# A change to a kernel

A Trainium2 kernel in Tile. Each change is traced through the code before it is run; then its result is given, and at the end why.

## The inputs

From the reference program:

~~~python
D_MODEL = 1024
BATCH = 1
SEQ = 512
DEPTH = 2
N_MIXERS = 2
EXPAND = 2
D_INNER = EXPAND * D_MODEL
HEAD_SIZE = 64
N_HEADS = D_INNER // HEAD_SIZE
LORA_DECAY = 64
LORA_A = 64
LORA_V = 32
N_LERP = 6
CONV_WIDTH = 3
N_RWKV = (DEPTH + 1) // 2
N_CONV = DEPTH // 2
RMS_EPS = 1e-6
GN_EPS = 64e-5
L2_EPS = 1e-12
DEPTH_2 = 1
CHUNK = 64
CONV_DIM = D_MODEL // 2
CONV_WIDTH_2 = 31
N_HEADS_2 = 8
HEAD_DIM = 64
ATT_DIM = N_HEADS_2 * HEAD_DIM
QBLOCK = 128
D_FF = ((8 * D_MODEL + 3 * 256 - 1) // (3 * 256)) * 256
EPS = 1e-6
IN_COLS = 2 * CONV_DIM + 3 * ATT_DIM + 2 * D_MODEL
_drawn_inputs = setup_inputs
def setup_inputs(seed=0):
    out = dict(first_inputs(seed))
    for name, value in second_inputs(seed + 1).items():
        if name != "x":
            out[name + "_2"] = value
    return out
def setup_inputs(seed=0):
    import zlib
    import numpy as np
    out = dict(_drawn_inputs(seed))
    spreads = {}
    factors = {'a_w1': 3.381,
     'a_w2': 3.38,
     'a_lnw': 3.843,
     'a_lnb': 3.817,
     'conv_ln_b_2': 5.103,
     'b_conv_branch_2': 2.964,
     'b_norm': 3.903}
    for name, (base, spread) in spreads.items():
        noise = np.random.default_rng([zlib.crc32(name.encode()), seed]).standard_normal(out[name].shape)
        drawn = base * np.exp(spread * noise) if base else spread * noise
        out[name] = __import__('jax').numpy.asarray(drawn.astype(out[name].dtype))
    for name, factor in factors.items():
        out[name] = (out[name] * factor).astype(out[name].dtype)
    return out
~~~

## The kernel

This version passes the check below. Parts that the changes do not touch are left out, as marked.

~~~python
from contextlib import ExitStack
from functools import partial
import concourse.bass as bass
import concourse.tile as tile
from concourse import mybir
from concourse._compat import with_exitstack
F32 = mybir.dt.float32
F32R = mybir.dt.float32r
I32 = mybir.dt.int32
AF = mybir.ActivationFunctionType
ALU = mybir.AluOpType
AX = mybir.AxisListType
PSUM = bass.MemoryType.PSUM
DRAM = bass.MemoryType.DRAM
P = 128
T = 512
NT = T // P
# ... lines 18 to 21 left out
C = 64
NC = T // C
# ... lines 24 to 30 left out
class Products:
# ... lines 32 to 34 left out
    def bank(self, name="b"):
# ... lines 36 to 49 left out
    def high(self, raw, nk, n, pool):
        hi = pool.tile([P, 1024], F32R, tag="wh", name="wh")
        copy = self.nc.scalar.copy(out=hi[:, :n], in_=raw[:, :n])
# ... lines 53 to 72 left out
    def feat_group(self, ws, x, late=()):
        nc = self.nc
        xh, xl = x
        late = list(late)
# ... lines 77 to 87 left out
    def dense_tok(self, pss, src, x, nk, done, tail=1, ahead=(), prep=None):
# ... lines 89 to 92 left out
        def mm(w, c, k, t):
            wh, wl = w
            kk = 2 * c + k
            s, e = kk == 0, kk == nk - 1
            th, tl = (z[kk][:, t * P:(t + 1) * P] for z in (xh, xl))
            nc.tensor.matmul(pss[t], th, wh[:, k, :], start=s, stop=False)
            nc.tensor.matmul(pss[t], th, wl[:, k, :], start=False, stop=False)
            nc.tensor.matmul(pss[t], tl, wh[:, k, :], start=False, stop=e)
# ... lines 101 to 119 left out
        for f, done in enumerate((first, finish)):
# ... lines 121 to 125 left out
def two_block_kernel(ctx, tc, A, out):
# ... lines 127 to 133 left out
    wraw = ctx.enter_context(tc.tile_pool(name="wraw", bufs=2))
    whl = ctx.enter_context(tc.tile_pool(name="whl", bufs=2))
    small = ctx.enter_context(tc.tile_pool(name="small", bufs=2))
    dram = ctx.enter_context(tc.tile_pool(name="dram", bufs=1, space=DRAM))
    rc = ctx.enter_context(tc.tile_pool(name="rc", bufs=1))
# ... lines 139 to 142 left out
    def split(hi, lo, src):
        copy = nc.scalar.copy(out=hi, in_=src)
# ... lines 145 to 168 left out
    ident = ctile([P, P], "ident")
# ... lines 170 to 211 left out
    with ExitStack() as rk_ctx:
        kept = rk_ctx.enter_context(tc.tile_pool(name="kept", bufs=1))
        first_ctx = rk_ctx.enter_context(ExitStack())
        hid = first_ctx.enter_context(tc.tile_pool(name="hid", bufs=1, side="right"))
# ... lines 216 to 232 left out
        kz = rk_ctx.enter_context(tc.tile_pool(name="kz", bufs=1))
        for name, shape in (("sums", [P, KI // 2, 2, NC, 2]), ("pcl", [P, KI // 2, 2, NC])):
            sconst[name] = kz.tile(shape, F32, tag=name, name=name)
        iv = rk_ctx.enter_context(tc.tile_pool(name="iv", bufs=1))
        shared = dict(xg=[], VU=[])
# ... lines 238 to 241 left out
def pre_phase(nc, tc, A, E):
    pack, col, cols, slot, power, hid = (E[k] for k in ("pack", "col", "cols", "slot", "power", "hid"))
    wraw, whl, small, ident, ones, x_v = (E[k] for k in ("wraw", "whl", "small", "ident", "ones", "x_v"))
# ... lines 245 to 251 left out
    with ExitStack() as s:
        hp = s.enter_context(tc.tile_pool(name="hp", bufs=1))
# ... lines 254 to 298 left out
        def value_out(f, pss):
            def done(t):
                st = hid.tile([P, T], F32, tag="N", name="vst", bufs=2)
# ... lines 302 to 309 left out
        def start():
            wv = value_weights(0)
            F, H, W, X, B, r = {}, {}, {}, {}, {}, {}
# ... lines 313 to 318 left out
            def mm(t, c, passes):
                for k in range(2):
                    for p in passes:
                        a, b = ((0, 0), (1, 0), (0, 1))[p]
                        kk = 2 * c + k
# ... lines 324 to 341 left out
            done = value_out(0, pss)
# ... lines 343 to 399 left out
        class Hidden:
# ... lines 401 to 412 left out
            def end(self):
# ... lines 414 to 478 left out
HEADS = (slice(0, 64), slice(64, 128))
def own(p, c):
    return (c + p) % 2
# ... lines 482 to 484 left out
    def op(self, eng, cost, fn, pri, key, deps=(), use=(), new=(), dma=0.0, mode=None):
        self.append(dict(eng=eng, cost=cost, fn=fn, pri=pri, key=key, deps=deps, use=use, new=new, dma=dma, mode=mode,
                         j=key[0]))
def emit_ops(nc, tc, ops, bufs):
    ET = mybir.EngineType
    order = list_schedule(ops, bufs)
    with tc.manual_schedule(engines={ET.PE, ET.DVE, ET.Activation, ET.Pool, ET.SP}):
        for o in order:
            o["fn"]()
INVERSE = dict(Nq=2, dn=1, X32=1, xtmp=1, Xd=1, X64=2, XT=1, FT=1)
def inverse(nc, E, L, q, pm, deps=()):
    iv, nD, shared = E["iv"], E["nD"], E["shared"]
    rmask, xone = (E["sconst"][k] for k in ("rmask", "xone"))
    S = shared[q] = {}
    op, pri = L.op, 20 if q == 0 else q - 0.5
    def K(*a):
        return (q,) + a
    if "FT" not in shared:
        shared["FT"] = iv.tile([P, 17, 32], F32, tag="FT", name="FT")
        nc.gpsimd.memset(shared["FT"], 0.0)
    FT = shared["FT"]
# ... lines 506 to 510 left out
    def n_diag(h):
        def go():
            N = S["N"].rearrange("p j hd cp c -> p (j hd cp) c")[64 * h + 32:64 * h + 64]
            nc.scalar.copy(out=N[:, :, 0:32], in_=N[:, :, 32:64])
        return go
    def dn(p):
        def go():
            if p == 0:
                S["dn"] = iv.tile([P, 2, 32, 32], F32, tag="dn", name="dn")
            src = S["N"][:, p].rearrange("p hd cp c -> p c (hd cp)")[:, 0:32, :]
            nc.vector.transpose(out=S["dn"][:, p].rearrange("p i (u g) -> p i u g", g=4),
                                in_=src.rearrange("p c (u o) -> p c u o", o=1).to_broadcast([P, 32, 8, 4]))
# ... lines 523 to 525 left out
        nc.scalar.copy(out=S["X32"].rearrange("p j c r -> p j (c r)"),
                       in_=over(xone.rearrange("p c r -> p (c r)"), 2))
# ... lines 528 to 531 left out
        def go():
            if i == 31:
                S["xtmp"] = iv.tile([P, 2, 80], F32, tag="xtmp", name="xtmp")
            w, c = 8 - i // 4, i // 4
            nc.vector.tensor_tensor(out=tmp(i),
                                    in0=S["dn"][:, :, i:i + 1, 0:i].to_broadcast([P, 2, w, i]),
                                    in1=S["X32"][:, :, c:, i:i + 1].to_broadcast([P, 2, w, i]), op=ALU.mult)
        return go
    def x_sub(i):
        def go():
            X = S["X32"][:, :, i // 4:, 0:i]
            nc.vector.tensor_tensor(out=X, in0=X, in1=tmp(i), op=ALU.subtract)
# ... lines 544 to 558 left out
        def go():
            if p == 0:
                S["Xd"] = iv.tile([P, 2, 8, 32], F32, tag="Xd", name="Xd")
            nc.vector.transpose(out=S["Xd"][:, p].rearrange("p u (c g) -> p c u g", g=4),
                                in_=S["X32"][:, p].rearrange("p c (u g) -> p c u g", g=4))
        return go
    def place(b):
        def go():
            if b == 0:
                S["X64"] = iv.tile([P, 16, C], F32, tag="X64", name="X64", bufs=2)
                S["X"] = S["X64"].rearrange("p (j hd cp) c -> p j hd cp c", j=2, hd=2)
            nc.scalar.activation(out=S["X64"][:, :, 32 * b:32 * b + 32],
                                 in_=S["Xd"].rearrange("p j u c -> p (j u) c"), func=AF.Copy,
                                 scale=rmask[:, b:b + 1])
        return go
    def xt():
        S["XT"] = iv.tile([P, 16, 32], F32, tag="XT", name="XT")
        nc.vector.transpose(out=S["XT"], in_=S["X64"][:, :, 0:32])
    def mm16(lhs, rhs, name):
        ps = pm.tile([P, 16, 32], F32, tag="m", name=name)
        for u in range(16):
            for pa in HEADS:
# ... lines 581 to 583 left out
    def ft_mm():
        N = S["N"].rearrange("p j hd cp c -> p (j hd cp) c")
# ... lines 586 to 588 left out
    def h_mm():
        flat = FT.rearrange("p u r -> p (u r)")
        S["ps_h"] = mm16(lambda pa, u: flat[pa, 32 * u:32 * u + 64], S["X64"][:, :, 32:64], "ps_h")
    def h_out(h):
        def go():
            r = slice(64 * h, 64 * h + 32)
            nc.scalar.activation(out=S["X64"][r, :, 32:64], in_=S["ps_h"][r], func=AF.Copy, scale=-1.0)
        return go
    for p in range(2):
        op("DVE", 0.43, xd(p), pri + 0.1, K("xd", p), prev, ["X32"] + (["Xd"] if p else []), [] if p else ["Xd"])
    for b in range(2):
        op("ACT", 0.6, place(b), pri + 0.1, K("place", b), [K("xd", 0), K("xd", 1)],
           ["Xd"] + (["X64"] if b else []), [] if b else ["X64"])
    op("DVE", 0.69, xt, pri + 0.1, K("xt"), [K("place", 0)], ["X64"], ["XT"])
    op("PE", 0.9, ft_mm, pri + 0.1, K("ft_mm"), [K("xt")], ["Nq", "XT"], ["m"], mode="q")
    op("ACT", 0.6, ft, pri + 0.1, K("ft"), [K("ft_mm")], [("m", "ft_mm")], ["FT"])
    op("PE", 0.9, h_mm, pri + 0.1, K("h_mm"), [K("ft"), K("place", 1)], ["FT", "X64"], ["m"], mode="q")
    for h in range(2):
        op("ACT", 0.6, h_out(h), pri + 0.1, K("h_out", h), [K("h_mm")], [("m", "h_mm"), "X64"])
def v_rows(nc, vD, t, j):
# ... lines 609 to 617 stand in the diff
        def go():
            if k == 0:
                xg.append(rc.tile([P, KD, T], F32R, tag="s2", name="xg_hi"))
                xg.append(rc.tile([P, KD, T], F32R, tag="s3", name="xg_lo"))
            nc.sync.dma_start(out=xg[1][:, k, :].bitcast(F32), in_=xgD[:, k, :])
        return go
    def xg_hi(k):
        def go():
            nc.scalar.copy(out=xg[0][:, k, :], in_=xg[1][:, k, :].bitcast(F32))
        return go
    def xg_lo(k):
        def go():
            nc.vector.tensor_tensor(out=xg[1][:, k, :], in0=xg[1][:, k, :].bitcast(F32),
                                    in1=xg[0][:, k, :].bitcast(F32), op=ALU.subtract)
        return go
    for k in range(KD):
        L.op("SP", 0.2, ld_xg(k), pri, (key, "ld_xg", k), deps, dma=1.2)
        L.op("ACT", 0.62, xg_hi(k), pri, (key, "xg_hi", k), [(key, "ld_xg", k)])
        L.op("DVE", 0.69, xg_lo(k), pri, (key, "xg_lo", k), [(key, "xg_hi", k)])
def first_loads(nc, L, E):
    S, kz, iv = E["shared"][0], E["kz"], E["iv"]
    def ld(tag, src, p, bufs):
        def go():
# ... lines 641 to 658 stand in the diff
    gate_input(nc, L, E, 200, [(15, "dense", 7)], 30.5)
def chunk_phase(nc, tc, A, E):
    col, xr, xk, hidw, hida, wraw, whl, hid, kz, kbD, zrD, nD, l2lo = (
        E[k] for k in ("col", "xr", "xk", "hidw", "hida", "wraw", "whl", "hid", "kz", "kbD", "zrD", "nD", "l2lo"))
    gmask = E["sconst"]["gmask"]
    reset, hind, rkind, half, sums, pcl = (E["sconst"][k] for k in ("reset", "hind", "rkind", "half", "sums", "pcl"))
    l2 = E["low_rank"]
    L = Ops()
    op = L.op
    with ExitStack() as s:
# ... lines 669 to 673 left out
        bufs1 = dict(sg=2, dec=2, inv=1, tha=1, kmod=2, kap=1, ksq=1, kap_p=1, rkp=1, rt=2, N=2)
        def st(shape, name):
            return sc.tile(shape, F32, tag=name, name=name, bufs=bufs1[name])
        def chunks(t):
            return t.rearrange("p (c s) -> p c s", s=C)
        def build(j):
# ... lines 680 to 684 left out
            def K(*a):
                return (j,) + a
# ... lines 687 to 690 left out
            for eng, cost, step, pri, key, deps, use, new in (
                    ("SP", 0.3, "load", j - 1.4, K("ld_l2"), [], [], ["l2r"]),
                    ("ACT", 0.31, "high", j - 0.5, K("l2h"), [K("ld_l2")], ["l2r"], ["l2h"]),
                    ("DVE", 0.33, "low", j - 0.5, K("l2l"), [K("l2h")], ["l2r", "l2h"], ["l2l"])):
                op(eng, cost if j else 0.0, partial(l2[step], S, j) if j else (lambda: None), pri, key, deps, use, new,
                   dma=0.7 if j else 0.0)
            def lora(i, x):
                def go():
                    ps = pl.tile([P, T], F32, tag="l", name=f"ps_l{i}")
                    nc.tensor.matmul(ps, S["lh"][:, i, :], x, start=True, stop=False)
                    nc.tensor.matmul(ps, l2lo[:, i, :], x, start=False, stop=True)
                    S[f"l{i}"] = chunks(ps)
                return go
            for i, x in enumerate((hidw, hida)):
                op("PE", 0.46, lora(i, x), j - 0.1 + 0.02 * i, K("lora", i), [K("l2l")], ["l2h", "l2l"], ["l"],
                   mode="w")
# ... lines 707 to 743 left out
                def go():
                    raw = S["raw", which] = wraw.tile([P, 1024], F32, tag="wr", name="wr")
                    nc.sync.dma_start(out=raw.rearrange("p (k f) -> p k f", k=KD),
                                      in_=A["a_w_in"][0, which][:, f0:f0 + P].rearrange("(k p) f -> p k f", p=P))
                return go
            def w_hi(which):
                def go():
                    S["wh", which] = whl.tile([P, 1024], F32R, tag="wh", name="wh")
                    nc.scalar.copy(out=S["wh", which], in_=S["raw", which])
                return go
            def w_lo(which, hf):
                def go():
                    if hf == 0:
                        S["wl", which] = whl.tile([P, 1024], F32R, tag="wl", name="wl")
                    sl = slice(T * hf, T * hf + T)
                    nc.vector.tensor_tensor(out=S["wl", which][:, sl], in0=S["raw", which][:, sl],
                                            in1=S["wh", which][:, sl].bitcast(F32), op=ALU.subtract)
                return go
            def dense(which, x, k):
# ... lines 763 to 771 left out
            for o, which, x in ((0, 1, xk), (1, 0, xr)):
# ... lines 773 to 776 left out
                def go(f):
                    return (lambda: None) if early else f
                op("SP", 0.0 if early else 0.2, go(ld_w(which)), p0 - 1.3, K("ld_w", which), new=["wr"],
                   dma=0.0 if early else 2.5)
# ... lines 781 to 814 left out
                nc.vector.tensor_tensor(out=blocks(S["KB"], mine), in0=pairs(S["kap_p"]), in1=pairs(S["inv"]),
                                        op=ALU.mult)
            op("DVE", 0.69, kb_b, j + 0.55, K("kb_b"), [K("kap_p"), K("inv"), K("kb_k")], ["inv", "kap_p", "KB"])
            def kb_k():
                S["KB"] = kz.tile([P, 1024], F32, tag="KB", name="KB", bufs=2)
                nc.vector.tensor_tensor(out=blocks(S["KB"], other), in0=pairs(S["kmod"]), in1=pairs(S["inv"]),
                                        op=ALU.mult)
            op("DVE", 0.69, kb_k, j + 0.52, K("kb_k"), [K("kmod"), K("inv")], ["kmod", "inv"], ["KB"])
            def zr_z():
                S["ZR"] = kz.tile([P, 1024], F32, tag="ZR", name="ZR", bufs=4)
                nc.vector.tensor_tensor(out=blocks(S["ZR"], mine), in0=pairs(S["kap"]), in1=pairs(S["dec"][:, :, 0:C]),
                                        op=ALU.mult)
            op("DVE", 0.69, zr_z, j + 0.53, K("zr_z"), [K("kap"), K("dec")], ["kap", "dec"], ["ZR"])
            def zr_r():
                nc.vector.tensor_tensor(out=blocks(S["ZR"], other), in0=pairs(rv()), in1=pairs(S["dec"][:, :, 1:]),
                                        op=ALU.mult)
# ... lines 831 to 850 left out
            def n_scale():
                rt = S["rt"].rearrange("p cp (hd o) -> p hd cp o", o=1).to_broadcast([P, 2, NT, C])
                nc.vector.tensor_tensor(out=S["N"], in0=S["N"], in1=rt, op=ALU.mult)
            op("DVE", 0.69, n_scale, j + 1.4, K("n_scale"), [K("n_mask"), K("sums")], ["N", "rt"])
            def store(src, dst):
                def go():
                    t = S[src]
                    nc.sync.dma_start(out=dst[j], in_=t if src != "N" else t.rearrange("p hd cp f -> p (hd cp f)"))
                return go
            op("SP", 0.2, store("KB", kbD), j + 0.9, K("st_kb"), [K("kb_b")], ["KB"], dma=2.5)
            op("SP", 0.2, store("ZR", zrD), j + 1.2, K("st_zr"), [K("zr_r")], ["ZR"], dma=2.5)
            op("SP", 0.2, store("N", nD), j + 1.5, K("st_n"), [K("n_scale")], ["N"], dma=1.3)
            def sums_mm():
                ps = S["ps_s"] = pn.tile([P, 2, NC, 2], F32, tag="s", name="ps_s")
                for c in range(NC):
                    u = own(p, c)
                    nc.tensor.matmul(ps[HEADS[u], 0, c // 2, :], S["ksq"][:, c, :], hind, start=True, stop=True,
                                     skip_group_check=True)
                    nc.tensor.matmul(ps[HEADS[1 - u], 1, c, :], S["rkp"][:, c, :], rkind[:, j, :], start=True,
                                     stop=True, skip_group_check=True)
            op("PE", 1.0, sums_mm, j + 1.31, K("sums_mm"), [K("ksq"), K("rkp")], ["ksq", "rkp"], ["s"], mode="h")
            def sums_out():
                rt = S["rt"] = st([P, NT, 2], "rt")
# ... lines 874 to 876 left out
                for h in range(2):
                    c0 = (h + p) % 2
                    nc.vector.tensor_copy(out=sums[HEADS[h], q, 1, 1 - c0::2, :], in_=S["ps_s"][HEADS[h], 1, 1 - c0::2, :])
                    nc.vector.tensor_copy(out=sums[HEADS[h], q, 0, c0::2, :], in_=rt[HEADS[h]])
            op("DVE", 1.0, sums_out, j + 1.35, K("sums"), [K("sums_mm")], ["s"], ["rt"])
        for j in range(KI):
            build(j)
        inverse(nc, E, L, 0, pm, [(j, "st_n") for j in range(2)])
        first_loads(nc, L, E)
        emit_ops(nc, tc, L, dict(l=2, k=2, s=1, n=1, wr=2, wh=2, wl=2, KB=2, ZR=4, m=1, **bufs1, **INVERSE))
def scan_phase(nc, tc, A, E):
    col, ident, mhalf, vD, xgD, yD, sgD, kbD, zrD, nD, rc, kz, wraw, whl = (
        E[k] for k in ("col", "ident", "mhalf", "vD", "xgD", "yD", "sgD", "kbD", "zrD", "nD", "rc", "kz", "wraw", "whl"))
    gmask, sums, pcl = (E["sconst"][k] for k in ("gmask", "sums", "pcl"))
    L = Ops()
    op = L.op
    Q = KI // 2
    with ExitStack() as s:
        sc = s.enter_context(tc.tile_pool(name="sc2", bufs=1))
        pd = s.enter_context(tc.tile_pool(name="pd", bufs=1, space=PSUM))
        pm = s.enter_context(tc.tile_pool(name="pm", bufs=3, space=PSUM))
        pc = s.enter_context(tc.tile_pool(name="pc", bufs=1, space=PSUM))
        def st(shape, name, bufs=1, dt=F32):
# ... lines 900 to 909 stand in the diff
            S = E["shared"][q]
            def K(*a):
                return (q,) + a
            def G(p):
                g = (2 * q + p) % 4
                return gs[g // 2][:, g % 2 * 2048:g % 2 * 2048 + 2048].rearrange("p (hd c s f) -> p hd c s f", hd=2,
                                                                                c=NC, s=2)
            def ld(tag, src, p, bufs):
                def go():
                    S[tag, p] = kz.tile([P, 1024], F32, tag=tag, name=tag, bufs=bufs)
                    nc.sync.dma_start(out=S[tag, p], in_=src[2 * q + p])
                return go
            def chunked(t):
                return t.rearrange("p (c s f) -> p c s f", c=NC, s=2)
            def ld_v(p):
                def go():
                    S["VU", p] = Vs[(2 * q + p) % 4]
                    v_rows(nc, vD, S["VU", p], 2 * q + p)
                return go
            def ld_vn():
                S["V"] = st([P, NC, 2, C], "V")
                for p in range(2):
                    v_rows(nc, vD, S["V"], 2 * q + p)
            loaded = q == 0
            if loaded:
                for p in range(2):
                    S["VU", p] = Vs[p]
            for p in range(0 if loaded else 2):
# ... lines 938 to 944 stand in the diff
                    ps = [pm.tile([P, 4, 2, C], F32, tag="m", name=f"ps_g{hd}") for hd in range(2)]
                    S["gps", p, b] = ps
                    kb, zr = chunked(S["KB", p]), chunked(S["ZR", p])
                    for c in range(4 * b, 4 * b + 4):
                        for slot in range(2):
                            for hd in range(2):
                                nc.tensor.matmul(ps[hd][HEADS[slot], c % 4, :, :], kb[HEADS[hd], c, slot, :],
                                                 zr[HEADS[hd], c, :, :], start=True, stop=True, skip_group_check=True)
                return go
            def mask(p, b, hd):
                def go():
                    m = gmask[:, 2 * C * p:2 * C * p + 4 * C]
                    nc.vector.tensor_tensor(
                        out=G(p)[:, hd, 4 * b:4 * b + 4, :, :].rearrange("p (a b) s f -> p a (b s f)", b=2),
                        in0=S["gps", p, b][hd].rearrange("p (a b) s f -> p a (b s f)", b=2), in1=over(m, 2),
                        op=ALU.mult)
                return go
            def kbt(p, b):
                def go():
                    ps = S["ps_t", p, b] = pm.tile([P, 4, P], F32, tag="m", name="ps_t")
                    for i in range(4):
                        nc.tensor.transpose(ps[:, i, :], chunked(S["KB", p])[:, 4 * b + i, :, :], ident)
                return go
            def kbt_out(p, b):
                def go():
                    if b == 0:
                        S["KBT", p] = st([P, NC, P], "KBT", 4)
                    nc.scalar.copy(out=S["KBT", p][:, 4 * b:4 * b + 4, :], in_=S["ps_t", p, b])
                return go
            for p in range(2):
                for b in range(2):
                    op("PE", 0.9, gram(p, b), q + 0.01 * (2 * p + b), K("gram", p, b),
                       [], [] if loaded else [("KB", "ld_kb", p), ("ZR", "ld_zr", p)],
                       ["m", "m"] + ([] if b else ["G"]), mode="q")
                    for hd in range(2):
                        op("DVE", 0.69, mask(p, b, hd), q + 0.01 * (2 * p + b), K("mask", p, b, hd),
                           [K("gram", p, b)], [("m", "gram", p, b), ("G", "gram", p, 0)])
            for p in range(2):
                for b in range(2):
                    op("PE", 0.44, kbt(p, b), q + 0.5, K("kbt", p, b), [K("gram", p, 1)], [] if loaded else [("KB", "ld_kb", p)],
                       ["m"] + ([] if b else ["KBT"]), mode="w")
                    op("ACT", 0.59, kbt_out(p, b), q + 0.5, K("KBT", p, b), [K("kbt", p, b)],
                       [("m", "kbt", p, b), ("KBT", "kbt", p, 0)])
            def mm(out, lhs, rhs, start=False):
                nc.tensor.matmul(out, lhs, rhs, start=start, stop=True, skip_group_check=True)
            def each(c):
                for hd in range(2):
                    for p in range(2):
                        yield hd, p, HEADS[own(p, c)], HEADS[1 - own(p, c)]
            def wy(pa, hd, c, y):
                return S["WY"][pa, hd, 2 * (c % 4) + y, :]
            def v_mm(c):
                def go():
# ... lines 998 to 1006 stand in the diff
                    for hd, p, u, v in each(c):
                        i, pa = (1 - own(p, c), v) if y else (own(p, c), u)
                        mm(wy(pa, hd, c, y), chunked(S["ZR", p])[HEADS[hd], c, i, :], S["St", c - 1][HEADS[hd], p, :])
                return go
            def wn(c):
                def go():
                    S["Wn"] = st([P, 2, C], "Wn", 2)
                    nc.scalar.activation(out=S["Wn"], in_=S["WY"][:, :, 2 * (c % 4), :], func=AF.Copy, scale=-1.0)
                return go
            def s_old(c):
# ... lines 1017 to 1046 stand in the diff
                    S["St", c] = st([P, 2, C], "St", 2)
# ... lines 1048 to 1057 stand in the diff
                    if b == 0:
                        S["Y"] = st([P, NC, 2, C], "Y", 2)
                    nc.scalar.copy(out=S["Y"][:, 4 * b:4 * b + 4, :, :].rearrange("p c hd f -> p hd c f"),
                                   in_=S["WY"][:, :, 1::2, :])
                return go
            zs = [] if loaded else [("ZR", "ld_zr", p) for p in range(2)]
            gg = [("G", "gram", p, 0) for p in range(2)]
            kk = [("KBT", "kbt", p, 0) for p in range(2)]
            vv = [] if loaded else [("VU", "ld_v", p) for p in range(2)]
            for c in range(NC):
                e = q - 100 + c / 8
# ... lines 1069 to 1104 stand in the diff
                    if b == 0:
                        S["mu"], S["var"], S["r"] = (st([P, 2, 8], n, 2) for n in ("mu", "var", "r"))
                    mu = S["mu"][:, b, :]
                    nc.vector.tensor_reduce(out=mu, in_=heads_of("Y", b), axis=AX.X, op=ALU.add)
                    nc.vector.tensor_scalar(out=mu, in0=mu, scalar1=-1.0 / 64, scalar2=None, op0=ALU.mult)
                return go
            def heads_of(n, b):
                return S[n][:, 4 * b:4 * b + 4, :, :].rearrange("p c hd f -> p (c hd) f")
            def var(b, u):
                def go():
                    scr = st([P, C], "scr")
                    nc.scalar.activation(out=scr, in_=heads_of("Y", b)[:, u, :], func=AF.Square,
                                         bias=S["mu"][:, b, u:u + 1], accum_out=S["var"][:, b, u:u + 1])
                return go
            def gn(b):
                def go():
                    v, r, mu = (S[n][:, b, :] for n in ("var", "r", "mu"))
                    nc.gpsimd.tensor_scalar(out=v, in0=v, scalar1=1.0 / 64, scalar2=64e-5, op0=ALU.mult, op1=ALU.add)
                    nc.gpsimd.tensor_tensor(out=r, in0=v, in1=mhalf[:, 0:1].to_broadcast([P, 8]), op=ALU.pow)
                    nc.gpsimd.tensor_tensor(out=mu, in0=mu, in1=r, op=ALU.mult)
                return go
            def scale(b, u):
                def go():
                    y = heads_of("Y", b)[:, u, :]
                    nc.scalar.activation(out=y, in_=y, func=AF.Identity, scale=S["r"][:, b, u:u + 1],
                                         bias=S["mu"][:, b, u:u + 1])
                return go
            def bonus(b):
                def go():
                    v = heads_of("V", b)
                    rk = sums[:, q, 1, 4 * b:4 * b + 4, :].rearrange("p c (hd o) -> p (c hd) o", o=1)
                    nc.vector.tensor_tensor(out=v, in0=v, in1=rk.to_broadcast([P, 8, C]), op=ALU.mult)
                return go
            def turn(b):
                def go():
                    for n in "VY":
                        ps = S["t" + n, b] = pm.tile([P, T], F32, tag="m", name="t" + n)
                        for i in range(4):
                            nc.tensor.transpose(ps[:, i * P:(i + 1) * P], S[n][:, 4 * b + i, :, :], ident)
# ... lines 1144 to 1148 left out
            def affine(p, b):
                def go():
                    if (p, b) == (0, 0):
                        S["yo"] = st([P, 2, T], "yo")
                    j = 2 * q + p
                    nc.scalar.activation(out=rows_of(p, b), in_=mine(S["tY", b], p), func=AF.Identity,
                                         scale=col("a_lnw", j), bias=col("a_lnb", j))
                return go
            def total(p, b):
                def go():
                    nc.vector.tensor_tensor(out=rows_of(p, b), in0=mine(S["tV", b], p), in1=rows_of(p, b), op=ALU.add)
                return go
            def y_store(p):
                def go():
                    nc.sync.dma_start(out=yD[(2 * q + p) * P:(2 * q + p + 1) * P, :], in_=S["yo"][:, p, :])
                return go
            e = q + 1.8
            for b in range(2):
# ... lines 1167 to 1175 left out
                op("DVE", 0.69, bonus(b), e, K("bonus", b), [K("ld_vn")], ["V"])
                op("PE", 0.88, turn(b), e, K("turn", b), [K("bonus", b), K("scale", b, 7)], ["V", "Y"], ["m", "m"],
                   mode="w")
                for p in range(2):
# ... lines 1180 to 1182 left out
                    op("DVE", 0.45, total(p, b), e, K("total", p, b), [K("affine", p, b)],
                       [("m", "turn", b), "yo"])
            for p in range(2):
                op("SP", 0.2, y_store(p), e, K("y_store", p), [K("total", p, 0), K("total", p, 1)], ["yo"], dma=1.0)
        xg = E["shared"]["xg"]
        def gate():
            def tile_ops(i):
                S = {}
                def K(*a):
                    return (100 + i,) + a
# ... lines 1193 to 1196 left out
                def w_hi():
                    S["wh"] = whl.tile([P, 1024], F32R, tag="wh", name="wh")
                    nc.scalar.copy(out=S["wh"], in_=S["raw"])
                def w_lo(hf):
                    def go():
                        if hf == 0:
                            S["wl"] = whl.tile([P, 1024], F32R, tag="wl", name="wl")
                        sl = slice(T * hf, T * hf + T)
                        nc.vector.tensor_tensor(out=S["wl"][:, sl], in0=S["raw"][:, sl],
                                                in1=S["wh"][:, sl].bitcast(F32), op=ALU.subtract)
                    return go
                def dense(k):
# ... lines 1209 to 1211 left out
                        wh, wl = (S[n].rearrange("p (k f) -> p k f", k=KD) for n in ("wh", "wl"))
                        nc.tensor.matmul(S["ps"], wh[:, k, :], xg[0][:, k, :], start=k == 0, stop=False)
                        nc.tensor.matmul(S["ps"], wh[:, k, :], xg[1][:, k, :], start=False, stop=False)
                        nc.tensor.matmul(S["ps"], wl[:, k, :], xg[0][:, k, :], start=False, stop=k == KD - 1)
                    return go
                def silu():
                    S["sg"] = st([P, T], "sgt", 2)
                    nc.scalar.activation(out=S["sg"], in_=S["ps"], func=AF.Silu)
                def sg_store():
# ... lines 1221 to 1227 stand in the diff
                    op("DVE", 0.69, w_lo(hf), p0 - 0.25, K("w_lo", hf), [K("w_hi")] + ([K("w_lo", 0)] if hf else []),
                       ["wr", "wh"] + (["wl"] if hf else []), [] if hf else ["wl"])
                for k in range(KD):
                    op("PE", 0.69, dense(k), p0 + k / 16, K("dense", k),
                       [K("w_lo", k // 4)] + ([K("dense", k - 1)] if k else when),
                       ["wh", "wl"] + (["d"] if k else []), [] if k else ["d"], mode="w")
                op("ACT", 0.5, silu, p0 + 0.5, K("silu"), [K("dense", 7)], ["d"], ["sgt"])
                op("SP", 0.2, sg_store, p0 + 0.5, K("sg_store"), [K("silu")], ["sgt"], dma=1.0)
            for i in range(KI):
                tile_ops(i)
# ... lines 1238 to 1244 stand in the diff
LAT = {("PE", "PE"): 0.0, ("POOL", "POOL"): 0.03, ("ACT", "ACT"): 0.0, ("SP", "SP"): 0.2, ("DVE", "DVE"): 0.127,
       ("ACT", "DVE"): 0.15, ("ACT", "PE"): 0.227, ("ACT", "POOL"): 0.16, ("DVE", "ACT"): 0.13, ("DVE", "PE"): 0.202,
       ("DVE", "POOL"): 0.15, ("PE", "ACT"): 0.25, ("PE", "DVE"): 0.2, ("POOL", "ACT"): 0.08, ("POOL", "DVE"): 0.08}
def list_schedule(ops, bufs):
    by_key = {}
    for i, o in enumerate(ops):
        o["i"] = i
        assert o["key"] not in by_key, o["key"]
# ... lines 1253 to 1258 left out
    for o in ops:
        us = []
        for u in o["use"]:
# ... lines 1262 to 1270 left out
            us.append((tag, maker["i"]))
            left[(tag, maker["i"])] = left.get((tag, maker["i"]), 0) + 1
        o["uses"] = us
        o["pre"] = sorted({by_key[d]["i"] for d in o["deps"]} | {m for _, m in us if m != o["i"]})
# ... lines 1275 to 1281 left out
    free = dict(PE=0.0, DVE=0.0, ACT=0.0, POOL=0.0, SP=0.0)
    ready = {e: [(0.0, o) for o in ops if o["eng"] == e and o["n"] == 0] for e in free}
    end, rings, done_use, order, mode, held, pipe = {}, {}, {}, [], None, set(), 0.0
# ... lines 1285 to 1300 left out
    while True:
# ... lines 1302 to 1338 left out
        if e == "PE":
            if o["mode"] != mode:
                cost += SWITCH
            mode = o["mode"]
# ... lines 1343 to 1365 left out
def post_phase(ctx, tc, A, out, E):
    nc = tc.nc
    col, ident, ones, split, slot = (E[k] for k in ("col", "ident", "ones", "split", "slot"))
    wraw, whl, x_v, after, yD, sgD = (E[k] for k in ("wraw", "whl", "x_v", "after", "yD", "sgD"))
# ... lines 1370 to 1373 left out
    small = ctx.enter_context(tc.tile_pool(name="small2", bufs=2))
# ... lines 1375 to 1377 left out
    bank, load_chunk, dense_feat, feat_group, dense_tok, out_proj = (
        M.bank, M.load_chunk, M.dense_feat, M.feat_group, M.dense_tok, M.out_proj)
# ... lines 1380 to 1397 left out
    def sums(name):
# ... lines 1399 to 1483 left out
    with ExitStack() as s:
# ... lines 1485 to 1504 left out
        late = []
# ... lines 1506 to 1508 left out
    with ExitStack() as s:
# ... lines 1510 to 1513 left out
        with tc.tile_pool(name="cq", bufs=1) as cq:
# ... lines 1515 to 1517 left out
            for f in range(KI):
                pu, pc_, pg, pb = group if f == 0 else [dense_feat(bank(), src, hl, KD) for src in z_srcs(f)]
                cu = cus[f % 2]
                us = cq.tile([P, T], F32, tag="us", name="us", bufs=2)
# ... lines 1522 to 1539 left out
        late = []
        ws = out_proj(A["b_w_out"][0], y2, KI, *two_norms(ep, gain, gain2, hl1, late), [src(i) for i in (4, 0, 5, 1)])
        late = [late[i] for i in (2, 4, 0, 1, 3, 5)]
# ... lines 1543 to 1547 left out
    with ExitStack() as s:
        mp = s.enter_context(tc.tile_pool(name="mp", bufs=1))
        conv = mp.tile([P, 4, T], F32, tag="conv", name="conv")
        at = tuple(mp.tile([P, 4, T], F32R, tag=f"at{i}", name=f"at{i}") for i in range(2))
# ... lines 1552 to 1554 left out
        with tc.tile_pool(name="mq", bufs=1) as mq:
# ... lines 1556 to 1631 left out
        with tc.tile_pool(name="mr", bufs=1) as mq:
# ... lines 1633 to 1646 left out
    with ExitStack() as s:
# ... lines 1648 to 1662 left out
        late = []
# ... lines 1664 to 1667 left out
    with ExitStack() as s:
# ... lines 1669 to 1672 left out
        with tc.tile_pool(name="fq", bufs=1) as fq:
# ... lines 1674 to 1693 left out
def attention(nc, tc, E):
    qT, kT, vt, at, mq, bank, filler = (E[k] for k in ("qT", "kT", "vt", "at", "mq", "bank", "filler"))
    tri_neg, ones_neg, cmask, split, table, after = (E[k] for k in ("tri_neg", "ones_neg", "cmask", "split", "table",
                                                                    "after"))
    heads = {}
    def scores(hd):
        hp = slice(64 * (hd % 2), 64 * (hd % 2) + 64)
        i0 = hd // 2
        zs, sps = [None] * NT, [None] * NT
        b13 = bank("z13")
        for i in (0, 1, 3, 2):
# ... lines 1705 to 1707 left out
            mm = nc.tensor.matmul(z, kT[hp, i0, i * P:(i + 1) * P], qT[hp, i0, i * P:], start=i != 3,
# ... lines 1709 to 1724 left out
    def weights(hd):
        hp = slice(64 * (hd % 2), 64 * (hd % 2) + 64)
        i0 = hd // 2
        zs, sps = heads[hd]
# ... lines 1729 to 1748 left out
    for hd in range(NH2):
# ... lines 1750 to 1778 left out
~~~

## The check

Each version is built for the chip and then run in the instruction-level simulator with its race detector on. The run must end, and the outputs must be finite and agree with the reference within bounds. A version can fail by a data race, a semaphore race, a deadlock, NaN or inf, wrong values, a read of memory that it has not written, or a refusal by the build. The simulator fills memory that was never written with NaN and refuses most reads of bytes that still belong to an earlier tile. Tile gives a tile its slot at its first write; tiles of one tag take their slots in the order in which the code first writes them, while other ready work may be reordered; a deadlock over slots is found when the kernel is built. The race detector takes semaphore waits and drains, with what follows from them, as order. Queue order serves between TensorE's matmuls and transposes, except in the row-tile case below; on another engine it does not order a compute instruction's write after an earlier compute instruction's read, whatever the distance. It also counts as data races, when nothing orders them, two engines on one PSUM bank and 32-partition quadrant, reads included; two matmuls from different row tiles of one tiling mode into one bank and quadrant; and two Pool instructions in which different Q7 cores both read or both write the same 16 partitions, the cores being counted from each operand's start partition. A wait on an engine's compute instruction covers its earlier compute instructions. Most reads of SBUF or PSUM bytes last written under another tensor's name are refused, padding included.

## Change 1, to the kernel above

~~~diff
--- before.py
+++ after.py
@@ -609,9 +609,6 @@
     vsrc = vD[:, j * P:(j + 1) * P].rearrange("(cp h s) f -> h s cp f", h=2, s=64)
     for h in range(2):
         nc.sync.dma_start(out=t[HEADS[1 - own(j % 2, h)], h::2, :, :].rearrange("p c hd f -> p c (hd f)"), in_=vsrc[h])
-def clear_own(nc, t, p):
-    for h in range(2):
-        nc.gpsimd.memset(t[HEADS[own(p, h)], h::2, :, :].rearrange("p c hd f -> p c (hd f)"), 0.0)
 def gate_input(nc, L, E, key, deps, pri):
     rc, xgD, xg = E["rc"], E["xgD"], E["shared"]["xg"]
     def ld_xg(k):
@@ -641,18 +638,13 @@
             S[tag, p] = kz.tile([P, 1024], F32, tag=tag, name=tag, bufs=bufs)
             nc.sync.dma_start(out=S[tag, p], in_=src[p])
         return go
-    def clear(p):
+    def ld_v(p):
         def go():
             E["shared"]["VU"].append(iv.tile([P, NC, 2, C], F32, tag=f"VU{p}", name=f"VU{p}"))
-            clear_own(nc, E["shared"]["VU"][p], p)
-        return go
-    def ld_v(p):
-        def go():
             v_rows(nc, E["vD"], E["shared"]["VU"][p], p)
         return go
     for p in range(2):
-        L.op("POOL", 1.1, clear(p), -5, (200, "clear", p))
-        L.op("SP", 0.4, ld_v(p), 30, (200, "ld_v", p), [(200, "clear", p), (12, "dense", 0)], dma=0.7)
+        L.op("SP", 0.4, ld_v(p), 30, (200, "ld_v", p), [(12, "dense", 0)] + ([(200, "ld_v", 0)] if p else []), dma=0.7)
         L.op("SP", 0.2, ld("KB", E["kbD"], p, 2), 31, (200, "ld_kb", p), [(15, "kb_b")], [], ["KB"], dma=2.5)
         L.op("SP", 0.2, ld("ZR", E["zrD"], p, 4), 31, (200, "ld_zr", p), [(15, "zr_z"), (200, "ld_kb", p)], [], ["ZR"],
              dma=2.5)
@@ -900,10 +892,6 @@
             return sc.tile(shape, dt, tag=name, name=name, bufs=bufs)
         gs = [rc.tile([P, KD, T], F32, tag=f"s{b}", name=f"g{b}").rearrange("p k f -> p (k f)") for b in range(2)]
         Vs = E["shared"]["VU"] + [st([P, NC, 2, C], f"VU{b}") for b in (2, 3)]
-        def clear():
-            for p in range(2):
-                clear_own(nc, Vs[2 + p], p)
-        op("POOL", 2.2, clear, -1.0, (0, "clear"))
         def build(q):
             if q:
                 inverse(nc, E, L, q, pm)
@@ -938,7 +926,7 @@
                 op("SP", 0.2, ld("KB", kbD, p, 2), q - 1.4, K("ld_kb", p),
                    [] if q == 0 else [(0, "kbt", p, 1)] if q == 1 else [(q - 1, "ld_kb", p)], [], ["KB"], dma=2.5)
                 op("SP", 0.2, ld("ZR", zrD, p, 4), q - 1.4, K("ld_zr", p), [K("ld_kb", p)] + ([(0, "zs", NC - 1, y) for y in range(2)] if q == 2 else []), [], ["ZR"], dma=2.5)
-                op("SP", 0.4, ld_v(p), q - 1.3, K("ld_v", p), [(0, "clear"), K("ld_zr", p)], [], ["VU"], dma=0.7)
+                op("SP", 0.4, ld_v(p), q - 1.3, K("ld_v", p), [K("ld_zr", p)], [], ["VU"], dma=0.7)
             op("SP", 0.8, ld_vn, q + 1.3, K("ld_vn"), [(q, "u", 0)], [], ["V"], dma=1.4)
             def gram(p, b):
                 def go():
@@ -998,9 +986,7 @@
                     if c % 4 == 0:
                         S["WY"] = pc.tile([P, 2, 8, C], F32, tag="wy", name="wy")
                     for hd, p, u, v in each(c):
-                        mm(wy(u, hd, c, 0), G(p)[:, hd, c, own(p, c), :], S["VU", p][:, c, hd, :], c % 4 == 0)
-                    for hd, p, u, v in each(c):
-                        mm(wy(v, hd, c, 1), G(p)[:, hd, c, 1 - own(p, c), :], S["VU", p][:, c, hd, :])
+                        mm(wy(u, hd, c, 0), G(p)[v, hd, c, own(p, c), :], S["VU", p][v, c, hd, :], c % 4 == 0)
                 return go
             def z_state(c, y):
                 def go():
@@ -1017,30 +1003,29 @@
                 def go():
                     S["us"] = pc.tile([P, 2, 8, C], F32, tag="us", name="us")
                     for p in range(2):
-                        for hd, hp in enumerate(HEADS):
-                            if c:
-                                mm(S["us"][hp, p, 2, :], ident[:, hp], S["St", c - 1][:, p, :], True)
+                        for hp in HEADS:
+                            mm(S["us"][hp, p, 2, :], ident[:, hp], S["St", c - 1][:, p, :], True)
+                return go
+            def u_mm(c):
+                def go():
+                    if c in (0, NC - 1):
+                        S["us"] = pc.tile([P, 2, 8, C], F32, tag="us", name="us")
+                    for hd, p, u, v in each(c):
+                        mm(S["us"][u, 0, hd, :], S["X"][u, p, hd, c // 2, :], S["Wn"][u, hd, :], c in (0, NC - 1) and hd == 0)
+                return go
+            def u_out(c, p):
+                def go():
+                    u = HEADS[own(p, c)]
+                    rn = sums[u, q, 0, c, :].rearrange("p (hd o) -> p hd o", o=1).to_broadcast([64, 2, C])
+                    nc.vector.tensor_tensor(out=S["VU", p][u, c, :, :], in0=S["us"][u, 0, 0:2, :], in1=rn, op=ALU.mult)
+                return go
+            def seen():
+                nc.scalar.copy(out=st([P, 2, 1], "seen"), in_=S["WY"][:, :, 0, 0:1])
+            def s_mm(c):
+                def go():
                     for p in range(2):
                         for hd, hp in enumerate(HEADS):
-                            mm(S["us"][hp, p, 2, :], S["KBT", p][:, c, hp], S["VU", p][:, c, hd, :], c == 0)
-                return go
-            def u_mm(c):
-                def go():
-                    if c == NC - 1:
-                        S["us"] = pc.tile([P, 2, 8, C], F32, tag="us", name="us")
-                    for hd, p, u, v in each(c):
-                        mm(S["us"][u, 0, hd, :], S["X"][u, p, hd, c // 2, :], S["Wn"][u, hd, :], c == NC - 1 and hd == 0)
-                return go
-            def u_out(c):
-                def go():
-                    S["U"] = st([P, 2, C], "UU", 2)
-                    rn = sums[:, q, 0, c, :].rearrange("p (hd o) -> p hd o", o=1).to_broadcast([P, 2, C])
-                    nc.vector.tensor_tensor(out=S["U"], in0=S["us"][:, 0, 0:2, :], in1=rn, op=ALU.mult)
-                return go
-            def s_add(c):
-                def go():
-                    for hd, p, u, v in each(c):
-                        mm(S["us"][HEADS[hd], p, 2, :], S["KBT", p][u, c, HEADS[hd]], S["U"][u, hd, :])
+                            mm(S["us"][hp, p, 2, :], S["KBT", p][:, c, hp], S["VU", p][:, c, hd, :], c == 0 and p == 1)
                 return go
             def s_new(c):
                 def go():
@@ -1048,10 +1033,12 @@
                     nc.vector.tensor_tensor(out=S["St", c], in0=S["us"][:, :, 2, :],
                                             in1=pcl[:, q, :, c:c + 1].to_broadcast([P, 2, C]), op=ALU.mult)
                 return go
-            def y_add(c):
-                def go():
-                    for hd, p, u, v in each(c):
-                        mm(wy(v, hd, c, 1), G(p)[u, hd, c, 1 - own(p, c), :], S["U"][u, hd, :])
+            def y_mm(c):
+                def go():
+                    for p in range(2):
+                        for hd in range(2):
+                            v = 1 - own(p, c)
+                            mm(wy(HEADS[v], hd, c, 1), G(p)[:, hd, c, v, :], S["VU", p][:, c, hd, :])
                 return go
             def y_out(b):
                 def go():
@@ -1069,36 +1056,38 @@
                 b = c // 4
                 w = [("wy", "v_mm", 4 * b)]
                 last, end = c == NC - 1, c % 4 == 3
-                opens = ("us", "u", c) if last else ("us", "s_old", c)
-                late = c in (0, 1, 2, 4, 5)
-                op("PE", 0.5, v_mm(c), e if c % 4 == 0 else e - 0.115, K("v_mm", c),
+                keep = 0 < c < NC - 1
+                opens = ("us", "s_old", c) if keep else ("us", "u", c)
+                op("PE", 0.23, v_mm(c), e - (0.115 if c % 4 else 0.0), K("v_mm", c),
                    [K("mask", p, b, hd) for p in range(2) for hd in range(2)] + ([K("y_out", 0)] if c == 4 else []) +
-                   ([K("u", c - 1)] + ([K("y_add", c - 2)] if c % 4 > 1 else []) if c % 4 else []),
-                   gg + vv + (w if c % 4 else []), [] if c % 4 else ["wy"], mode="h")
+                   ([K("u", c - 1)] if c % 4 else []),
+                   gg + vv + (w if c % 4 else []), [] if c % 4 else ["wy"], mode="q")
+                st_ = [("St", "s_new", c - 1)]
+                if c == 4:
+                    op("ACT", 0.2, seen, e, K("seen"), [K("v_mm", 4)], w)
+                if keep:
+                    op("PE", 0.25, s_old(c), e + 0.005, K("s_old", c), [K("zs", c, 1)], st_, ["us"], mode="h")
                 if c:
                     for y in range(2):
-                        op("PE", 0.15, z_state(c, y), e, K("zs", c, y), [K("zs", c, 0)] if y else [K("v_mm", c), K("s_new", c - 1)],
-                           zs + [("St", "s_new", c - 1)] + w, mode="q")
+                        op("PE", 0.15, z_state(c, y), e, K("zs", c, y), [K("zs", c, 0)] if y else
+                           [K("v_mm", c), K("s_new", c - 1)] + ([K("seen")] if c == 4 else []), zs + st_ + w, mode="q")
                 op("ACT", 0.3, wn(c), e, K("wn", c), [K("zs", c, 1) if c else K("v_mm", 0)], w, ["Wn"])
+                op("PE", 0.26, u_mm(c), e, K("u", c),
+                   [K("wn", c)] + ([K("s_old", c)] if keep else []) +
+                   ([] if c or not q else [K("h_out", 0), K("h_out", 1), K("place", 0)]),
+                   ([] if q == 0 else ["X64"]) + [("Wn", "wn", c)] + ([opens] if keep else []), [] if keep else ["us"],
+                   mode="q")
+                done = [K("u_out", c, p) for p in range(2)]
+                for p in range(2):
+                    op("DVE", 0.23, u_out(c, p), e, K("u_out", c, p), [K("u", c)], [opens] + vv)
                 if not last:
-                    op("PE", 0.5 if c else 0.27, s_old(c), e + 0.005, K("s_old", c),
-                       [K("zs", c, 1)] if c else [K("KBT", p, b) for p in range(2) for b in range(2)],
-                       kk + vv + ([("St", "s_new", c - 1)] if c else []), ["us"], mode="h")
-                op("PE", 0.26, u_mm(c), e, K("u", c),
-                   [K("wn", c)] + ([] if last else [K("s_old", c)]) +
-                   ([] if c or not q else [K("h_out", 0), K("h_out", 1), K("place", 0)]),
-                   ([] if q == 0 else ["X64"]) + [("Wn", "wn", c)] + ([] if last else [opens]), ["us"] if last else [],
-                   mode="q")
-                op("DVE", 0.3, u_out(c), e, K("u_out", c), [K("u", c)], [opens], ["UU"])
-                op("PE", 0.25, y_add(c), e + 0.007, K("y_add", c), [K("u_out", c)] + ([K("u", c + 1)] if late else []),
-                   gg + w + [("UU", "u_out", c)], mode="q")
-                if not last:
-                    op("PE", 0.15, s_add(c), e + 0.009, K("s_add", c),
-                       [K("u_out", c)] + ([K("v_mm", c + 1)] if (c + 1) % 4 else []) + ([] if late else [K("y_add", c)]),
-                       kk + [opens, ("UU", "u_out", c)], mode="q")
-                    op("DVE", 0.3, s_new(c), e, K("s_new", c), [K("s_add", c)], [opens], ["St"])
+                    op("PE", 0.27, s_mm(c), e, K("s_mm", c), done + ([K("v_mm", c + 1)] if (c + 1) % 4 else [K("y_mm", c)]) +
+                       ([] if c else [K("KBT", p, b) for p in range(2) for b in range(2)]), kk + vv + [opens], mode="h")
+                    op("DVE", 0.3, s_new(c), e, K("s_new", c), [K("s_mm", c)], [opens], ["St"])
+                op("PE", 0.27, y_mm(c), e + 0.006, K("y_mm", c), done + ([] if end else [K("s_mm", c)]),
+                   gg + vv + w, mode="h")
                 if end:
-                    op("ACT", 0.6, y_out(b), e + 0.04, K("y_out", b), [K("y_add", i) for i in range(4 * b, c + 1)],
+                    op("ACT", 0.6, y_out(b), e + 0.04, K("y_out", b), [K("y_mm", i) for i in range(4 * b, c + 1)],
                        w + (["Y"] if b else []), [] if b else ["Y"])
             def mean(b):
                 def go():
@@ -1221,7 +1210,7 @@
                     nc.sync.dma_start(out=sgD[i * P:(i + 1) * P, :], in_=S["sg"])
                 p0 = 1.2 + i / 2
                 at = max(0.0, (i - 1) * Q / (KI - 1))
-                when = [(int(at), "u_out", int((at % 1) * 8))] if i else []
+                when = [(int(at), "u_out", int((at % 1) * 8), 1)] if i else []
                 op("SP", 0.2, ld_w, p0 - 1.0, K("ld_w"), [], [], ["wr"], dma=2.5)
                 op("ACT", 1.04, w_hi, p0 - 0.3, K("w_hi"), [K("ld_w")], ["wr"], ["wh"])
                 for hf in range(2):
@@ -1238,7 +1227,7 @@
         for q in range(Q):
             build(q)
         gate()
-        emit_ops(nc, tc, L, dict(KB=2, ZR=4, V=1, VU=4, m=3, G=4, KBT=4, wy=1, UU=2, **INVERSE,
+        emit_ops(nc, tc, L, dict(KB=2, ZR=4, V=1, VU=4, m=3, G=4, KBT=4, wy=1, **INVERSE,
                                  Wn=2, us=1, St=2, Y=2, mu=2, yo=1, wr=2, wh=2, wl=2, d=1, sgt=2))
 SWITCH = 0.2
 GRACE = dict(PE=0.45, DVE=0.2, ACT=0.2, POOL=99.0, SP=99.0)
~~~

### Trace

1. The diff, hunk by hunk.
 - `clear_own` and both POOL clears go. In `first_loads`, `ld_v(p)` allocates VU0/VU1 (pool `iv`) and DMAs the V rows. The scan's VU2/VU3 are first written by `ld_v` of q=1.
 - The q>0 `ld_v` loses `(0, "clear")` and keeps `K("ld_zr", p)`.
 - `v_mm` contracts only rows `v` (64) and writes only the y=0 columns of wy.
 - `s_old` becomes the identity product alone and exists only for 0<c<7. `u_mm` opens us at c=0 and c=7.
 - `u_out(c, p)` writes U into VU's own rows; tag UU goes. `seen` is a new ACT read of wy. `s_mm` and `y_mm` contract all 128 rows of VU.
 - Op dependencies, the gate's `when` and the bufs dict follow.

2. Are VU's own rows ever read unwritten, now that nothing zeroes them? For c=0, p=0, own=0: `v_rows` with h=0 fills HEADS[1] of chunks 0,2,4,6. `u_out(0,0)` fills HEADS[0] of chunk 0. For c=3, p=1, own=0: h=1 fills HEADS[1-own(1,1)]=HEADS[1] of odd chunks, and U fills HEADS[0]. For c=7, p=0, own=1: V is in HEADS[0], U in HEADS[1]. `v_mm` reads `S["VU", p][v, c, hd, :]`, V rows only. `s_mm` and `y_mm` read `[:, c, hd, :]`, and both list `done`, which is both `u_out` ops. Every row has a writer under its own tile name first.

3. Is the arithmetic the same? The old state sum was identity·St + KBT·V (own rows zero) + KBT[u]·U. Now `s_old` gives the first term, and one product over V and U rows gives the other two. The Y column likewise was G·V + G[u]·U and is now one `y_mm` with `G(p)[:, hd, c, v, :]`, where v=1-own, the same slot as before. `u_out`'s shapes are [64,2,64] for the VU slice, the us slice and `rn`. It has one PSUM input and one SBUF input, all starting at partition u, which VectorE may take.

4. Written bits in wy. The tile is 4096 bytes, so hd picks a bank. `v_mm(0)` starts with True for all four matmuls: bank hd, p=0 in one half and p=1 in the other, so each bank × half is cleared once and its y=0 columns written. The odd columns stay clear. `y_mm(0)` with start False therefore overwrites them; `zs(c,1)` does so at c≥1 and `y_mm(c)` adds. c=5 uses columns 2 and 3 with start False, still clear. c=4 opens a new tile with start True. `y_out` reads `1::2` after every `y_mm` of its half.

5. Written bits in us. At c=0, `u_mm` starts at hd==0 for both halves and clears bank 0; hd=1 overwrites on clear bits. `s_mm` then writes column 2: p=0 lands in the cleared bank 0 and overwrites, while p=1 has `c == 0 and p == 1` and clears bank 1. At c=3, `s_old` starts column 2 in both banks, `u_mm` overwrites columns 0 and 1, and `s_mm` adds to column 2. At c=7 there is only `u_mm`. PSUM is consistent with the Trainium skill's PSUM rule that a start clears bits over bank × quadrants.

6. Could different row tiles of one mode meet? `v_mm` was 128 rows and is now a 64-row matmul: output half h comes from row tile 1-h. `z_state` in bank hd comes from row tile hd. Where h==hd they differ on one bank and quadrant, and queue order is not enough.
 - zs(c) after v_mm(c), c=1: `s_mm(0)` lists `K("v_mm", 1)`, so v_mm(1) precedes it on PE; `s_new(0)` waits for s_mm(0) and zs(1) waits for St. The wait covers v_mm(1). The same holds for c=7 through s_mm(6).
 - c=4: s_mm(3) lists `y_mm(3)` instead. Here `seen` reads `WY[:, :, 0, 0:1]`, both banks and all partitions, after v_mm(4). zs(4,0) writes those columns, so it waits on ACT. Closed.
 - v_mm(c+1) after zs(c): `K("u", c)` puts it behind u_mm(c), which waits for `wn(c)`, an ACT read of the same banks after zs(c,1).
 - v_mm(4) and the next pair's v_mm(0) take the single wy slot after `y_out`.
 `u_mm` has row tile u on quadrant u always, and nothing else in us uses 64 rows; `s_old`, `s_mm` and `y_mm` are 128-row.

7. Cycles? v_mm(c+1) needs u(c); s_mm(c) needs u_out(c) and v_mm(c+1); y_mm(c) needs s_mm(c) except at c=3 and 7. s_mm(3) needs y_mm(3), which has `end` and so no s_mm. No cycle. us with one slot: s_old(c) follows zs(c,1), which follows s_new(c-1), the last reader with u_out(c-1). `st_` at c=0 names s_new(-1) but is not used there. No printed line still names clear, s_add, y_add or UU; line 556's neighbourhood (`prev`) is left out.

8. Allocation of VU0/VU1 by append: `ld_v(1)` lists `(200, "ld_v", 0)`, so index p exists. VU2/VU3 have distinct tags. `seen` is [P,2,1] and replaces the larger UU, so space shrinks.

9. Reuse of VU: q=2 takes `Vs[0]` and `Vs[1]` from q=0. VU=4 counts only q=1 and q=2, since q=0 is `loaded` with `vv = []`. What keeps ld_v(2) after q=0's last read? `ld_v` lists `K("ld_zr", p)`, and ld_zr(2) lists `(0, "zs", 7, y)`. Formerly VU's last read, v_mm(7), preceded zs(7). Now u_out(7) and y_mm(7) come after zs(7), so no printed dependency covers them. If ld_v(2) were emitted first, Tile would keep that order and y_mm(0,7) would use q=2's V: wrong values.

10. Times after zs(0,7): wn about 0.25+0.3; u 0.23+0.26; two u_out 0.2+0.46 and 0.13; y_mm starts after 0.2, with switches of 0.2, near 2.0 to 2.4. ld_v(2,0) needs ld_zr(2,0), 0.2 plus a 2.5 transfer, so about 2.7 at the earliest, later if weight loads share the pipe. y_mm has priority near -99, ahead of filler work, though a 1.04 `w_hi` in progress on ACT could eat the margin. The scheduler's loop is left out, so this is likely in order, not proven.

11. Weighing. Bits, row tiles, initialisation and cycles close on printed lines. The riskiest new access on banks is `v_mm` against `z_state`, closed by the s_mm dependency and `seen`. The remaining exposure is ld_v(2) against y_mm(0,7), which timing favours; if it goes the other way, the result is wrong values. A pass is forecast.

Verdict before the run: it passes the check (chance of passing: 68 in 100).

### Result

The version passed the check. It also gave the right result on a Trainium2 chip.

## Why change 1 passed

A near version failed with a data race:

~~~text
PsumBankConflict: PSUM bank conflict (core 0): PE WRITE(wy_4280) and the earlier PE WRITE(wy_4280) both use PSUM bank 4, partitions 0-31, and nothing orders them: the earlier instruction is PE instruction #2098 and engine PE is only synchronized with PE instructions through #2094. PSUM collision: two Tensor Engine matmuls from different row tiles (stationary operands at SBUF partitions 64 and 0, tiling mode 64x64) write the same PSUM bank quadrant (partitions 0-63 and 0-63) without ordering. The PE array runs different row tiles of one tiling mode concurrently; on trn2 this is NRT error 1004 (PSUM_COLLISION) at 4 or more fp32 columns per matmul and silently wrong sums at 1-2 columns.
[cut]
~~~

From that version to this one (the hunks that bear on the fault; one other is left out):

~~~diff
--- before.py
+++ after.py
@@ -1020,4 +1020,6 @@
                     nc.vector.tensor_tensor(out=S["VU", p][u, c, :, :], in0=S["us"][u, 0, 0:2, :], in1=rn, op=ALU.mult)
                 return go
+            def seen():
+                nc.scalar.copy(out=st([P, 2, 1], "seen"), in_=S["WY"][:, :, 0, 0:1])
             def s_mm(c):
                 def go():
@@ -1062,11 +1064,12 @@
                    gg + vv + (w if c % 4 else []), [] if c % 4 else ["wy"], mode="q")
                 st_ = [("St", "s_new", c - 1)]
+                if c == 4:
+                    op("ACT", 0.2, seen, e, K("seen"), [K("v_mm", 4)], w)
                 if keep:
-                    op("PE", 0.25, s_old(c), e + 0.005 * (c != 4), K("s_old", c),
-                       [K("s_new", 3), K("v_mm", 4)] if c == 4 else [K("zs", c, 1)], st_, ["us"], mode="h")
+                    op("PE", 0.25, s_old(c), e + 0.005, K("s_old", c), [K("zs", c, 1)], st_, ["us"], mode="h")
                 if c:
                     for y in range(2):
                         op("PE", 0.15, z_state(c, y), e, K("zs", c, y), [K("zs", c, 0)] if y else
-                           [K("v_mm", c), K("s_new", c - 1)] + ([K("s_old", 4)] if c == 4 else []), zs + st_ + w, mode="q")
+                           [K("v_mm", c), K("s_new", c - 1)] + ([K("seen")] if c == 4 else []), zs + st_ + w, mode="q")
                 op("ACT", 0.3, wn(c), e, K("wn", c), [K("zs", c, 1) if c else K("v_mm", 0)], w, ["Wn"])
                 op("PE", 0.26, u_mm(c), e, K("u", c),
~~~

The weak place is chunk 4. `v_mm(4)` opens a new wy tile with 64-row matmuls (`G(p)[v, hd, c, own(p, c), :]`). Then `z_state(4, 0)` writes the same columns from row tile hd. For output half h, `v_mm` uses row tile 1-h, so the two differ where h equals hd.

In the other chunks with a `z_state`, `s_mm(c - 1)` lists `K("v_mm", c)`, and the wait on `s_new(c - 1)` covers `v_mm`. `s_mm(3)` does not list `v_mm(4)`.

What holds there is `seen`. ACT reads `S["WY"][:, :, 0, 0:1]`, both banks and all partitions, after `v_mm(4)`. `zs(4, 0)` writes those bytes, so PE must wait for ACT, and ACT has waited for `v_mm(4)`.

The near version put `s_old(4)` between them. That is another PE instruction and to the race detector adds only queue order; its DVE wait on `s_new(3)` need not cover `v_mm(4)`. Its message names two matmuls on wy from row tiles 64 and 0, with PE synchronized only through #2094 when #2098 was the earlier write. The pair is likely `v_mm(4)` and `zs(4)`.

The rule, stated by the message, the check and the Trainium skill's PSUM page, is that different row tiles of one mode on one bank and quadrant need ordering between them, such as a wait or an explicit drain.

The trace in hindsight. Step 6 decided it: it found the row-tile hazard and closed chunk 4 with `seen`, as the near run confirms.

One false statement, in step 9: "VU=4 counts only q=1 and q=2". Every q from 1 takes `["VU"]`. The printed `(15, "kb_b")`, with `Q = KI // 2`, points to eight pairs, so q=1 to 7 count. Only q=0 is outside.

Step 10 rested on the left-out scheduler loop and estimated times. The pass settles that doubt for the order actually built: `ld_v` of q=2 did no harm to the last use of q=0's VU. No printed dependency forces that order. Step 7's remark on `prev` also rested on left-out lines.

To carry over. When a TensorE product is narrowed to 64 rows, check each bank and quadrant it shares with matmuls from the other row tile, at every chunk including the one that opens a new PSUM tile. Between two of one tiling mode, a wait that covers the earlier matmul or an explicit drain must stand for the race detector; to it an intervening PE instruction with only queue order does not serve.
